# A change to a kernel

A Trainium2 kernel in raw Bass for eight cores. Each change is traced through the code before it is run; then its result is given, and at the end why.

## The inputs

From the reference program:

~~~python
D_MODEL = 1024
BATCH = 16
SEQ = 2048
DEPTH = 1
GRID_W = 64
HEAD_DIM = 64
N_Q_HEADS = 8
N_KV_HEADS = 2
Q_PER_KV = N_Q_HEADS // N_KV_HEADS
ATTN_WIDTH = N_Q_HEADS * HEAD_DIM
KV_WIDTH = N_KV_HEADS * HEAD_DIM
LRU_WIDTH = D_MODEL - ATTN_WIDTH
LRU_BLOCKS = 8
LRU_BLOCK = LRU_WIDTH // LRU_BLOCKS
CONV_WIDTH = 4
LRU_C = 8.0
D_MIX = ATTN_WIDTH + LRU_WIDTH
D_IN = ATTN_WIDTH + 2 * KV_WIDTH + 2 * LRU_WIDTH
D_FF = -(-8 * D_MODEL // (3 * 256)) * 256
Q_BLOCK = 128
ROPE_THETA = 10000.0
EPS = 1e-6
kernel_name = "hymba_attn_rglru_hybrid_encoder"
def setup_inputs(seed: int = 0) -> dict:
    key = jax.random.key(seed)
    ks = jax.random.split(key, 24)
    f32 = jnp.float32
    def nrm(k, shape, fan_in, extra=1.0):
        return jax.random.normal(k, shape, f32) * (fan_in ** -0.5) * extra
    def gain(k, shape):
        return 1.0 + 0.02 * jax.random.normal(k, shape, f32)
    def bias(k, shape):
        return 0.02 * jax.random.normal(k, shape, f32)
    res_scale = (2.0 * DEPTH) ** -0.5
    x = jax.random.normal(ks[0], (BATCH, SEQ, D_MODEL), f32)
    norm_mix = gain(ks[1], (DEPTH, D_MODEL))
    w_in = nrm(ks[2], (DEPTH, D_MODEL, D_IN), D_MODEL)
    q_norm = gain(ks[3], (DEPTH, HEAD_DIM))
    k_norm = gain(ks[4], (DEPTH, HEAD_DIM))
    conv_w = nrm(ks[5], (DEPTH, CONV_WIDTH, LRU_WIDTH), CONV_WIDTH)
    conv_b = bias(ks[6], (DEPTH, LRU_WIDTH))
    w_rgate = nrm(ks[7], (DEPTH, 2, LRU_BLOCKS, LRU_BLOCK, LRU_BLOCK), LRU_BLOCK)
    b_rgate = bias(ks[8], (DEPTH, 2, LRU_WIDTH))
    w_igate = nrm(ks[9], (DEPTH, 2, LRU_BLOCKS, LRU_BLOCK, LRU_BLOCK), LRU_BLOCK)
    b_igate = bias(ks[10], (DEPTH, 2, LRU_WIDTH))
    a_pow_c = jax.random.uniform(ks[11], (DEPTH, 2, LRU_WIDTH), f32, 0.9, 0.999)
    a_base = a_pow_c ** (1.0 / LRU_C)
    lru_lambda = jnp.log(a_base) - jnp.log1p(-a_base)
    out_norm_attn = gain(ks[12], (DEPTH, ATTN_WIDTH))
    out_norm_lru = gain(ks[13], (DEPTH, LRU_WIDTH))
    w_out = nrm(ks[14], (DEPTH, D_MIX, D_MODEL), D_MIX, res_scale)
    norm_ffn = gain(ks[15], (DEPTH, D_MODEL))
    w_gate = nrm(ks[16], (DEPTH, D_MODEL, D_FF), D_MODEL)
    w_up = nrm(ks[17], (DEPTH, D_MODEL, D_FF), D_MODEL)
    w_down = nrm(ks[18], (DEPTH, D_FF, D_MODEL), D_FF, res_scale)
    return {"x": x, "norm_mix": norm_mix, "w_in": w_in, "q_norm": q_norm, "k_norm": k_norm,
            "conv_w": conv_w, "conv_b": conv_b, "w_rgate": w_rgate, "b_rgate": b_rgate,
            "w_igate": w_igate, "b_igate": b_igate, "lru_lambda": lru_lambda,
            "out_norm_attn": out_norm_attn, "out_norm_lru": out_norm_lru, "w_out": w_out,
            "norm_ffn": norm_ffn, "w_gate": w_gate, "w_up": w_up, "w_down": w_down}
~~~

## The kernel

This version passes the check below. Parts that the changes do not touch are left out, as marked.

~~~python
from contextlib import ExitStack
import numpy as np
import concourse.bass as bass
import concourse.mybir as mybir
from concourse.bass_utils import run_bass_kernel_spmd
F32 = mybir.dt.float32
BF16 = mybir.dt.bfloat16
ALU = mybir.AluOpType
AF = mybir.ActivationFunctionType
N_CORES = 8
S = 2048
NSEQ = 2
NT = NSEQ * S
D = 1024
DFF = 2816
NFC = DFF // 128
EPS = 1e-6
C_GMIX, C_GFFN, C_GQ, C_GK, C_GATT, C_GLRU = 0, 8, 16, 17, 18, 22
C_CW, C_CB, C_BR, C_BI, C_LAM, C_EPS, C_ONE = 26, 42, 46, 54, 62, 70, 71
V_HBR, V_HBI, V_C1, V_Q = 0, 8, 16, 32
FC_ORDER = (4, 5, 0, 1, 2, 3, 6, 7, 8, 9, 10, 11, 12, 13)
UNITS = ((0, 0), (1, 1), (0, 1), (1, 0))
NPB = 4
NQ = 2
NSTEP = 256
RING_EARLY, RING_MID, RING_LATE = (6, 4, 2), (10, 7, 2), (16, 11, 4)
MID, LATE = 4, 4
class Region:
    def __init__(self, arena, start, end):
        self.arena, self.start, self.end, self.ptr = arena, start, end, start
    def alloc(self, shape, dt):
        n = 1
        for s in shape[1:]:
            n *= s
        nbytes = n * (4 if dt == F32 else 2)
        nbytes_al = (nbytes + 31) // 32 * 32
        off = self.ptr
        assert off + nbytes_al <= self.end, (off, nbytes_al, self.end)
        self.ptr += nbytes_al
        v = self.arena[:, off // 2:(off + nbytes) // 2]
        if dt == F32:
            v = v.bitcast(F32)
        if len(shape) == 3:
            v = v.rearrange("p (a b) -> p a b", a=shape[1])
        if len(shape) == 4:
            v = v.rearrange("p (a b c) -> p a b c", a=shape[1], b=shape[2])
        return v
class Queue:
    def __init__(self, engine, rides):
        self.e, self.rides = engine, rides
        self.met = {}
        self.held = None
    def wait_ge(self, sem, value):
        if value <= 0 or self.met.get(sem.num, 0) >= value:
            return
        self.met[sem.num] = value
        if not self.rides:
            self.e.wait_ge(sem, value)
            return
        if self.held is not None:
            self.e.wait_ge(self.held[0], self.held[1])
        self.held = (sem, value)
    def at(self, ins):
        if self.held is not None:
            ins._wait_ge(self.held[0], self.held[1])
            self.held = None
        return ins
KINDS = {
    "xss": ("PE", 0.22), "pj": ("PE", 1.75), "qy": ("PE", 0.22), "qz": ("PE", 0.45), "score": ("PE", 0.36),
    "pv": ("PE", 0.8), "gate": ("PE", 0.22), "mss": ("PE", 0.22), "hss": ("PE", 0.22), "out": ("PE", 1.75),
    "gu": ("PE", 1.75), "dn": ("PE", 2.4),
    "xsq": ("ACT", 0.59), "xr": ("ACT", 1.35), "ev": ("ACT", 0.6), "qr": ("ACT", 1.35), "exp": ("ACT", 1.02),
    "tanh": ("ACT", 0.63), "decay": ("ACT", 1.1), "root": ("ACT", 1.1), "mr": ("ACT", 1.35), "hr": ("ACT", 1.35),
    "hsq": ("ACT", 0.59), "gt": ("ACT", 0.6),
    "u": ("DVE", 0.72), "qm": ("DVE", 1.42), "rot": ("DVE", 0.72), "o": ("DVE", 1.25),
    "sums": ("DVE", 0.3), "tap": ("DVE", 1.6), "gx": ("DVE", 1.6), "rx": ("DVE", 1.3), "scan": ("DVE", 2.45),
# ... lines 77 to 81 left out
    "cl": ("SP", 0.1), "zg": ("SP", 0.1), "lrs": ("SP", 0.1), "rec": ("SP", 0.1), "res": ("SP", 0.3),
    "attl": ("SP", 0.2),
}
RANK = {'xss': 0, 'pj': 6.5, 'qy': 1, 'qz': 2, 'score': 1, 'pv': 2.5, 'gate': 2, 'mss': 0.5, 'hss': 3.5, 'out': 4, 'gu': 8, 'dn': 5.5, 'xsq': 3, 'xr': 3.0, 'ev': 1, 'qr': 0, 'exp': 2, 'tanh': 2, 'decay': 4, 'root': 3, 'mr': 4, 'hr': 0.5, 'hsq': 3.5, 'gt': 2.0, 'u': 5.5, 'qm': 0, 'rot': 1, 'o': 1, 'sums': 3.0, 'tap': 5.5, 'gx': 2.5, 'rx': 3, 'scan': 0.5, 'lro': 6.5, 'att': 2.5, 'msq': 2, 'mnm': 0.5, 'ra': 0.5, 'hadd': 1, 'u2': 2, 'gs': 0, 'ff': 0, 'hd': 2, 'st': 0, 'tap0': 1.5, 'cast': 2.5, 'square': 0, 'both': 3.0, 'wcast': 1.5, 'hs': 3.5, 'x': 2, 'rope': 2, 'q': 0.5, 'sl': 0.5, 'os': 1.0, 'rs': 2, 'cl': 0, 'zg': 0, 'lrs': 3.5, 'rec': 1.5, 'res': 0, 'attl': 2.0}
KB = {"x": 512, "rope": 512, "q": 128, "os": 256, "sl": 16, "rs": 16, "cl": 512, "zg": 512, "lrs": 256, "rec": 512, "res": 2048,
      "attl": 512, "st": 256, "hs": 256, "wcast": 1024}
TABLES = {"xr": "L", "qr": "L", "mr": "L", "hr": "L", "exp": "EL", "decay": "EL", "tanh": "EG", "gt": "EG", "root": "Q"}
QK = (0, 2, 3, 4, 5)
PJ_ORDER = (0, 1, 2, 6, 3, 7, 4, 8, 5, 9, 10, 11, 12, 13)
EARLY = 54
LAG = 0.2
SWITCH = 1.3
KB_PER_US = 235.0
RELEASE_EARLY = 0.401
PACE = 3.208
C1_AT = ((0, 4), (0, 20), (1, 20), (2, 6))
def next_of(counts, item):
    counts[item[0]] = counts.get(item[0], 0) + 1
    return counts[item[0]] - 1
def all_items():
    of = {kind: [] for kind in KINDS}
    def add(*item):
        of[item[0]].append(item)
# ... lines 105 to 122 left out
        for kind in ("rec", "res", "hss", "hr"):
# ... lines 124 to 145 left out
    for s in range(NSEQ):
        for cc in range(4):
# ... lines 148 to 152 left out
            for n in range(4):
                for half in range(2):
                    for b in range(2):
                        add("gate", s, cc, n, half, b)
                        add("tanh", s, cc, n, half, b)
                for kind in ("gx", "decay", "square", "root", "rx", "scan"):
                    add(kind, s, cc, n)
        for n in range(16):
            add("q", s, n)
# ... lines 162 to 184 left out
def score_of(i):
    s, si = divmod(i, NSTEP)
    return ("score", s, si, 1) if i < EARLY else ("score", s, si - si % 2, 2)
def qk_item(kind, m):
    return (kind, m // 5, QK[m % 5])
def after(item):
    kind = item[0]
# ... lines 192 to 195 left out
        return [("rot", g - 2, 5), ("xsq", 0, 7)]
    if kind == "xsq":
        k = item[2]
        return [("pj", g - 1, XSQ_AT), ("x", g, k // 2), ("xss", g, k - 4) if k > 3 else ("xss", g - 1, k + 4)]
    if kind == "xss":
        return [("xsq",) + item[1:]]
    if kind == "xr":
# ... lines 203 to 207 left out
    if kind in ("ev", "qy", "qr", "qm", "qz", "rot", "st") and item[2] in QK:
# ... lines 209 to 235 left out
        before = [("exp",) + divmod(i - 1, NSTEP)] if i else []
# ... lines 237 to 258 left out
    if kind in ("cl", "tap0", "tap", "cast", "zg", "both", "lro", "lrs"):
        s, cc, h = item[1:4]
# ... lines 261 to 275 left out
        if kind == "lro":
            return [("zg", s, cc, h), ("both", s, cc, h), ("lrs",) + divmod(4 * s + cc - 1, 4) + (h,)]
        return [("lro", s, cc, h)]
    if kind in ("gate", "tanh", "gx", "decay", "square", "root", "rx", "scan"):
        s, cc, n = item[1:4]
        ci, (sm, h) = 4 * s + cc, UNITS[n]
        if kind == "gate":
# ... lines 283 to 285 left out
            return [("gate",) + item[1:]]
        if kind == "gx":
            return [("tanh", s, cc, n, 1, 1), ("tap", s, cc, h, 3)]
        if kind == "decay":
            return [("tanh", s, cc, n, 1, 1)]
        if kind == "square":
            return [("decay", s, cc, n), ("lrs" if n == 1 else "lro",) + divmod(ci - 1, 4) + (1,)]
        if kind == "root":
            held = n - n % (4 if s == 0 else 2) + (3 if s == 0 else 1)
            return [("square", s, cc, held)]
        if kind == "rx":
            return [("gx", s, cc, n), ("root", s, cc, n)]
        return [("rx", s, cc, n)]
    if kind == "rec":
        return [("lrs", g // 4, 3, 1), ("out", g - 1, 7)]
    if kind == "res":
# ... lines 302 to 310 left out
        before = [("msq", g, grp, j - 1)] if j else [("msq", g, 0, 3), ("mss", g, 0)] if grp else [("hadd", g - 1, 7), ("hss", g - 1)]
# ... lines 312 to 334 left out
        cast = [("wcast", "wu" if item[3] else "wg", min(item[2] // 2 | 1, 10))] if g == 0 else []
# ... lines 336 to 349 left out
def paced(i):
    n = int((i - PACE_FROM) / 2 * PACE / 16)
    if n < 0:
        return []
    g, fc = divmod(n, 34)
    return [("gu", g, min(fc, NFC - 1), 1)]
PACE_FROM = 125
MIX_RING, DOWN_RING = 6, 4
def to_mixer(of, known):
    goal = ("gu", 0, 0, 0)
    prior = {x: [p for p in after(x) if p in known] for x in known}
# ... lines 361 to 370 left out
        elif p not in seen:
# ... lines 372 to 383 left out
    at = {kind: 0 for kind in of}
# ... lines 385 to 389 left out
    free_at, owed, held, blockers = [0.0] * 8, 0, [], []
# ... lines 391 to 393 left out
        item = of[kind][at[kind]]
# ... lines 395 to 409 left out
        if kind in ("out", "gu") and len(tiles["out"]) >= MIX_RING:
            t = max(t, tiles["out"][-MIX_RING] + 4.0)
        if kind == "dn" and len(tiles["dn"]) >= DOWN_RING:
            t = max(t, tiles["dn"][-DOWN_RING] + 4.5)
# ... lines 414 to 418 left out
        for kind, items in of.items():
# ... lines 420 to 442 left out
        _, t, kind, tables = best
        item = of[kind][at[kind]]
        engine, cost = KINDS[kind]
# ... lines 446 to 453 left out
        if kind in KB:
# ... lines 455 to 471 left out
        if kind in ("out", "gu", "dn"):
            tiles["dn" if kind == "dn" else "out"].append(end)
# ... lines 474 to 484 left out
W_IN_AT = 12.0
W_IN_STEP = 1.9
LATER = {("out", "wcast"): 8.0, ("gu", "wcast"): 8.0, ("dn", "wcast"): 8.0, ("sums", "sl"): 6.0, ("sl", "os"): 4.0, ("rs", "sums"): 1.0, ("attl", "rs"): 3.0, ("att", "attl"): 2.0, ("lro", "zg"): 3.0, ("lro", "lrs"): 6.0, ("tap0", "cl"): 3.0, ("square", "lrs"): 5.0, ("o", "os"): 4.0}
CAST_ROOM = 5.197
CAST_AT = 54
CAST_STEP = -0.299
WORTH = 0.15
XSQ_AT = 6
SPARE = {'pj': 0, 'xss': 2, 'gate': 0}
AGE = 0.025
TAIL = 0.02
FEAR = 0.284
class Slots:
    def __init__(self):
        self.last = {}
        self.held = {}
    def free(self, allowed):
        return [b for b in allowed if b not in self.held.values()]
    def take(self, allowed, user, reader=None):
        slot = min(self.free(allowed), key=lambda b: self.last.get(b, (-1,))[0])
        before = self.last.get(slot, (-1, None))[1]
        self.last[slot] = (max([x[0] for x in self.last.values()], default=-1) + 1, user)
        if reader is not None:
            self.held[reader, user] = slot
        return slot, before
    def read(self, reader):
        for held in [x for x in self.held if x[0] == reader]:
            del self.held[held]
FREED_BY = {"qy": "qr", "qz": "rot", "mss": "mr", "hss": "hr", "out": "ra"}
def freed_by(item):
    kind = item[0]
# ... lines 516 to 526 left out
def bank_keys(item):
    kind = item[0]
    if kind == "xss":
        return [item[:2]] if item[2] == 0 else []
    if kind == "dn":
        return [item[:3]] if item[3] == 0 else []
    return [item] if kind in ("pj", "gate") or kind == "gu" or kind in FREED_BY else []
def frees(item):
    kind = item[0]
    if kind in ("xr", "qm", "qr", "rot", "tanh", "mr", "hr", "ra", "gs", "ff", "hd"):
        return [item]
    return [item] if kind == "ev" and item[2] not in QK else []
def place(plan):
    banks, bank_of, bank_before = Slots(), {}, {}
# ... lines 541 to 544 left out
    at = 0
    while at < len(plan):
        item = plan[at]
        kind = item[0]
# ... lines 549 to 571 left out
        if kind in ("out", "gu"):
# ... lines 573 to 588 left out
    def w_loads(ns):
        for n in ns:
            out.append(("wload", n))
            if n + 1 < len(w_slot) and w_before[n + 1] is None and w_slot[n + 1] >= RING_EARLY[0]:
                w_loads([n + 1])
    def d_loads(ns):
        for n in ns:
            out.append(("dload", n))
            if n + 1 < len(d_slot) and d_before[n + 1] is None and d_slot[n + 1] >= RING_EARLY[1]:
                d_loads([n + 1])
    d_no = 0
    for item in plan:
# ... lines 601 to 606 left out
        if item[0] in ("out", "gu"):
# ... lines 608 to 612 left out
def build():
    nc = bass.Bass("TRN2", target_bir_lowering=False)
    def din(name, shape):
        return nc.dram_tensor(name, list(shape), F32, kind="ExternalInput").ap()
    def scratch(name, shape, dt):
        return nc.dram_tensor(name, list(shape), dt, kind="Internal").ap()
# ... lines 619 to 627 left out
    rope = din("rope", [128, 2, S])
    outT = nc.dram_tensor("outT", [D, NT], F32, kind="ExternalOutput").ap()
# ... lines 630 to 642 left out
    plan, bank_of, bank_before, taken, w_no, w_tile, w_slot, w_before, d_slot, d_before = place(order_all())
    with ExitStack() as st:
        ARENA = 212832
        arena = st.enter_context(nc.sbuf_tensor("arena", [128, ARENA // 2], BF16))
        ps_all = st.enter_context(nc.psum_tensor("ps_all", [128, 4096], F32))[:]
        def bank(b, n=512):
            return ps_all[:, b * 512:b * 512 + n]
        RC0 = Region(arena, 0, 6144)
        PR = RC0.alloc([128, 72], F32)
        DV = RC0.alloc([128, 40], F32)
        cm_bf = RC0.alloc([128, 2, 128], BF16)
        Wg = RC0.alloc([128, 16, 128], BF16)
        ones_bf, blk_bf = cm_bf[:, 0, :], cm_bf[:, 1, :]
        RKV = Region(arena, RC0.ptr, RC0.ptr + 16384)
        kT, V = [], []
        for _ in range(2):
            kT.append(RKV.alloc([128, S], BF16))
            V.append(RKV.alloc([128, 16, 128], BF16))
        RB = Region(arena, RKV.end, RKV.end + 18944)
# ... lines 662 to 666 left out
        RCC = Region(arena, RB.end, RB.end + 71776)
        xlp = RCC.alloc([128, 1030], F32)
        xc = [RCC.alloc([128, 1024], F32) for _ in range(2)]
        xcb = [RCC.alloc([128, 1024], BF16) for _ in range(2)]
        us = [RCC.alloc([128, 1024], F32) for _ in UNITS]
        zg = RCC.alloc([128, 1024], F32)
        lro = [RCC.alloc([128, 1024], BF16), us[1].bitcast(BF16)[:, 0:1024]]
        ua, ut = [], []
        for n in range(4):
            if n == 2:
# ... lines 677 to 680 left out
        RA = Region(arena, AD0, ARENA)
        w_in_bf = RA.alloc([128, 14, 8, 128], BF16)
        xin = RA.alloc([128, 8, 512], F32)
        uT = [RA.alloc([128, 8, 512], BF16) for _ in range(2)]
        ropet = [RA.alloc([128, 2, 512], F32) for _ in range(2)]
        xsq = [RA.alloc([128, 512], BF16) for _ in range(4)]
        rb = RA.alloc([128, 512], F32)
        sqb = [RA.alloc([128, 512], BF16) for _ in range(NQ)]
        rsb = [RA.alloc([128, 512], F32) for _ in range(NQ)]
# ... lines 690 to 694 left out
        RD = Region(arena, AD0, ARENA)
# ... lines 696 to 703 left out
        hsq = [RD.alloc([128, 512], F32) for _ in range(2)]
# ... lines 705 to 708 left out
        RM = Region(arena, RB.start, RB.end)
        wr += [RM.alloc([128, 8, 128], BF16) for _ in range(RING_MID[0] - RING_EARLY[0])]
        wdb += [RM.alloc([128, NFC // 2, 128], BF16) for _ in range(RING_MID[1] - RING_EARLY[1])]
        RL = Region(arena, RCC.start, H1)
        wr += [RL.alloc([128, 8, 128], BF16) for _ in range(RING_LATE[0] - RING_MID[0])]
        wdb += [RL.alloc([128, NFC // 2, 128], BF16) for _ in range(RING_LATE[1] - RING_MID[1])]
        tg += [RL.alloc([128, 512], F32) for _ in range(RING_LATE[2] - RING_MID[2])]
        def col(t, c):
            return t[:, c:c + 1]
        def signal(name):
            return st.enter_context(nc.semaphore(name))
        landed = {}
        def landing(name):
            sem = signal(name)
            landed[sem.num] = [sem, 0]
            return sem
        def landings(name, n):
            return [landing("%s%d" % (name, i)) for i in range(n)]
        def starts(ins, sem):
            landed[sem.num][1] += 16
            return ins.then_inc(sem, 16)
# ... lines 730 to 735 left out
        xl_in, zg_in, lro_out = landing("xl_in"), landing("zg_in"), landings("lro_out", 2)
# ... lines 737 to 739 left out
        consts_v, consts_a, halo_set = signal("consts_v"), signal("consts_a"), signal("halo_set")
        x_sq, x_ss, x_rs, x_u = signal("x_sq"), signal("x_ss"), signal("x_rs"), signal("x_u")
        proj, v_out, staged = signal("proj"), signal("v_out"), signal("staged")
        q_sq, q_ss, q_rs, q_nm, q_pm, q_rt = (signal("q_" + n) for n in ("sq", "ss", "rs", "nm", "pm", "rt"))
        scored, exped, weighed, o_out, sum_all, sum_inv = (signal(n) for n in ("scored", "exped", "weighed", "o_out", "sum_all", "sum_inv"))
        tap0, taps, xc_bf = signal("tap0"), signal("taps"), signal("xc_bf")
        gated, tanhed, decayed, squared = signal("gated"), signal("tanhed"), signal("decayed"), signal("squared")
        gate_x, rooted, rooted_x, scanned = signal("gate_x"), signal("rooted"), signal("rooted_x"), signal("scanned")
        both_dirs, lro_set = signal("both_dirs"), signal("lro_set")
        at_scaled, v_chain, n_acc, n_ss, n_rs = (signal(n) for n in ("at_scaled", "v_chain", "n_acc", "n_ss", "n_rs"))
# ... lines 750 to 752 left out
        def qk_no(g, pos):
            return 5 * g + (0 if pos == 0 else pos - 1)
        def gate_no(s, cc, n, q, b):
            return 16 * (4 * s + cc) + 4 * n + 2 * q + b
        def released(key):
# ... lines 758 to 783 left out
        def pair(i):
            if i < EARLY:
                return 0, i
            return 2 * (i % 2), EARLY if i == EARLY else 0 if i == EARLY + 1 else i - 1
        def stored_q(s, j, qc):
            m = 4 * (4 * s + qc) + j
            return qst_out[m % 4], 16 * (m // 4 + 1)
        def stored_stg(s, c, j):
            m = 8 * (4 * s + c) + j
            return stg_out[m % 4], 16 * (m // 4 + 1)
# ... lines 794 to 797 left out
        def w_there(n):
            return wr_in[w_slot[n]], 16 * w_count[n]
        def d_there(n):
            return wd_in[d_slot[n]], 16 * d_count[n]
        def cast_rows(name, i):
            if name == "wo":
                rows = slice(i * 256, i * 256 + 256)
                return w_out[rows], wo_s[rows], wo_cast[0], 4
            if name == "wd":
                rows = slice(i * 128, i * 128 + 128)
                return w_down[rows], wd_s[rows], wd_cast[i // 2], 2
            rows = slice(i * 256, i * 256 + 256)
            sem, n = i // 2, 1 if i == 10 else 2
            return (w_gate[rows], wg_s[rows], wg_cast[sem], n) if name == "wg" else (w_up[rows], wu_s[rows], wu_cast[sem], n)
        def w_source(n):
            kind, g, i = w_tile[n][:3]
            name = "wo" if kind == "out" else "wu" if w_tile[n][3] else "wg"
            _, bf, sem, casts = cast_rows(name, i // 2)
            half = i % 2 * 128
            return bf[half:half + 128], sem, 16 * casts
        def d_source(n):
            oc, hf = n // 2 % 8, n % 2
            _, bf, sem, casts = cast_rows("wd", oc)
            return bf[:, hf * 1408:hf * 1408 + 1408], sem, 16 * casts
        def flat(buf):
            return buf.rearrange("p a b -> p (a b)")
        block = st.enter_context(nc.Block())
        @block.tensor
        def _(engine):
            q = Queue(engine, False)
            mm = engine.matmul
            def bank_free(key):
                before = bank_before[key]
                for sem, value in released(before) if before else ():
                    q.wait_ge(sem, value)
                return bank(bank_of[key])
            def attention_bank(b):
                for sem, value in released(taken[b]):
                    q.wait_ge(sem, value)
            for item in plan:
                kind = item[0]
                g = item[1] if len(item) > 1 else 0
                if kind == "xss":
                    k = item[2]
                    if k == 0:
                        q.wait_ge(cm_in, 32)
                        bank_free(("xss", g))
                    q.wait_ge(x_sq, 8 * g + k + 1)
                    mm(bank(bank_of[("xss", g)]), lhsT=ones_bf, rhs=xsq[k % 4], start=k == 0, stop=k == 7).then_inc(x_ss, 1)
                elif kind == "pj":
                    pos = item[2]
                    fc = FC_ORDER[pos]
# ... lines 850 to 954 left out
        def _(engine):
            q = Queue(engine, True)
            act = engine.activation
            def rstd(ss, count, no, out, done, scale):
                q.wait_ge(ss, count)
                q.at(act(out=out, in_=no, func=AF.Ln, bias=col(PR, C_EPS), scale=scale)).then_inc(done[0], 1)
                q.wait_ge(done[0], done[1])
                q.at(act(out=out, in_=out, func=AF.Exp, scale=-0.5)).then_inc(done[0], 1)
            for item in plan:
                kind = item[0]
                g = item[1] if len(item) > 1 else 0
                if kind == "consts":
                    q.wait_ge(prm_in, 16)
                    q.at(act(out=DV[:, V_C1:V_C1 + 8], in_=PR[:, C_LAM:C_LAM + 8], func=AF.Exp, scale=-1.0)).then_inc(consts_a, 1)
                    q.wait_ge(consts_a, 1)
                    q.at(act(out=DV[:, V_C1:V_C1 + 8], in_=DV[:, V_C1:V_C1 + 8], func=AF.Ln, bias=col(PR, C_ONE),
                             scale=1.0)).then_inc(consts_a, 1)
                elif kind == "xsq":
                    k = item[2]
                    q.wait_ge(x_ss, 8 * g + k - 3)
                    q.wait_ge(x_in[k // 2], 16 * (g + 1))
                    q.at(act(out=xsq[k % 4], in_=xin[:, k, :], func=AF.Square)).then_inc(x_sq, 1)
                elif kind == "xr":
                    q.wait_ge(x_u, 8 * g)
                    rstd(x_ss, 8 * g + 8, bank(bank_of[("xss", g)]), rb, (x_rs, 2 * g + 1), 1.0 / D)
                elif kind == "ev":
                    pos = item[2]
                    src = bank(bank_of[("pj",) + item[1:]])
                    if pos == 1:
                        s, c = divmod(g, 4)
                        q.wait_ge(proj, 14 * g + 2)
                        q.at(act(out=V[s][:, c * 4:c * 4 + 4, :], in_=src.rearrange("p (a b) -> p a b", a=4),
                                 func=AF.Copy)).then_inc(v_out, 1)
                    elif pos < 6:
                        m = qk_no(g, pos)
                        q.wait_ge(q_ss, m - NQ + 1)
                        q.wait_ge(proj, 14 * g + PJ_ORDER.index(pos) + 1)
                        q.at(act(out=sqb[m % NQ], in_=src, func=AF.Square)).then_inc(q_sq, 1)
                    else:
                        m = 8 * g + pos - 6
# ... lines 995 to 1001 left out
                elif kind == "exp":
                    i = NSTEP * g + item[2]
                    q.wait_ge(weighed, ((i - NPB) | 1) + 1)
                    q.wait_ge(scored, i + 1)
                    q.at(act(out=Pb[i % NPB], in_=bank(pair(i)[0], 1024), func=AF.Exp, scale=0.125)).then_inc(exped, 1)
                elif kind == "tanh":
                    s, cc, n, half, b = item[1:]
                    sm, h = UNITS[n]
                    ci, w = 4 * s + cc, n if s == 0 else n % 2
                    q.wait_ge(scanned, 4 * ci + n - 3 if s == 0 else 4 * ci + n - 1)
                    q.wait_ge(consts_v, 1)
                    dst, bc = ((ua[w], V_HBR), (ut[w], V_HBI))[b]
                    m = gate_no(s, cc, n, half, b)
                    q.wait_ge(gated, m + 1)
                    q.at(act(out=dst[:, half * 512:half * 512 + 512], in_=bank(bank_of[("gate",) + item[1:]]), func=AF.Tanh,
                             bias=col(DV, bc + sm * 4 + cc), scale=0.5)).then_inc(tanhed, 1)
                elif kind == "decay":
                    s, cc, n = item[1:]
                    w, c1 = n if s == 0 else n % 2, col(DV, V_C1 + UNITS[n][0] * 4 + cc)
                    q.wait_ge(consts_v, 2)
                    q.wait_ge(tanhed, gate_no(s, cc, n, 1, 1) + 1)
                    q.at(act(out=ua[w], in_=ua[w], func=AF.Exp, bias=c1, scale=c1)).then_inc(decayed, 1)
                elif kind == "root":
                    s, cc, n = item[1:]
                    q.wait_ge(consts_v, 3)
                    q.wait_ge(squared, 4 * (4 * s + cc) + n + 1)
                    q.at(act(out=us[n], in_=us[n], func=AF.Sqrt, bias=col(DV, V_Q), scale=-0.25)).then_inc(rooted, 1)
                elif kind == "mr":
                    z = 3 * g + item[2]
# ... lines 1031 to 1035 left out
                elif kind == "hsq":
# ... lines 1037 to 1040 left out
                    q.wait_ge(res_added, 8 * g + k + 1)
                    q.at(act(out=acc if k == 0 else hsq[k % 2], in_=hT[g % 2][:, k, :], func=AF.Square)).then_inc(h_sq, 1)
                elif kind == "hr":
                    z = 3 * g + 2
                    q.wait_ge(mx_nm, 8 * g + 8)
                    rstd(n_ss, z + 1, bank(bank_of[("hss", g)]), rf, (n_rs, 2 * z + 1), 1.0 / D)
                elif kind == "gt":
                    f = NFC * g + item[2]
                    late = g >= LATE
                    if late:
                        q.wait_ge(lro_set, 16)
                        q.wait_ge(lro_out[0], 128)
                        q.wait_ge(lro_out[1], 128)
                    q.wait_ge(ff_set, f - 3 if late and f >= NFC * LATE + 4 else f - 1)
                    q.wait_ge(w_used, w_no[("gu", g, item[2], 0)] + 1)
                    q.at(act(out=tg[f % (RING_LATE[2] if late else RING_EARLY[2])], in_=bank(bank_of[("gu", g, item[2], 0)]),
                             func=AF.Tanh, scale=0.5)).then_inc(g_tanh, 1)
        @block.vector
        def _(engine):
# ... lines 1060 to 1062 left out
            for item in plan:
                kind = item[0]
                g = item[1] if len(item) > 1 else 0
                if kind == "consts":
                    q.wait_ge(prm_in, 16)
                    q.at(engine.tensor_scalar(out=DV[:, V_HBR:V_HBR + 16], in0=PR[:, C_BR:C_BR + 16], scalar1=0.5,
                                              scalar2=None, op0=ALU.mult)).then_inc(consts_v, 1)
                    q.wait_ge(consts_a, 2)
                    q.at(engine.tensor_scalar(out=DV[:, V_C1:V_C1 + 8], in0=DV[:, V_C1:V_C1 + 8], scalar1=-4.0,
                                              scalar2=None, op0=ALU.mult)).then_inc(consts_v, 1)
                    engine.memset(DV[:, V_Q:V_Q + 1], 0.25).then_inc(consts_v, 1)
                    engine.memset(xlp[:, 0:1], 0.0).then_inc(halo_set, 1)
                    engine.memset(xlp[:, 1027:1029], 0.0).then_inc(halo_set, 1)
                elif kind == "u":
# ... lines 1077 to 1079 left out
                    q.at(stt(out=uT[g % 2][:, k, :], in0=xin[:, k, :], scalar=col(PR, C_GMIX + k), in1=rb,
                             op0=ALU.mult, op1=ALU.mult)).then_inc(x_u, 1)
                elif kind == "qm":
                    m = qk_no(g, item[2])
# ... lines 1084 to 1124 left out
                elif kind == "gx":
# ... lines 1126 to 1128 left out
                    q.wait_ge(tanhed, gate_no(s, cc, n, 1, 1) + 1)
                    q.at(stt(out=ut[w], in0=ut[w], scalar=1.0, in1=xc[h], op0=ALU.add, op1=ALU.mult)).then_inc(gate_x, 1)
                elif kind == "rx":
                    s, cc, n = item[1:]
                    w, m = n if s == 0 else n % 2, 4 * (4 * s + cc) + n
                    q.wait_ge(gate_x, m + 1)
                    q.wait_ge(rooted, m + 1)
                    q.at(tt(out=ut[w], in0=ut[w], in1=us[n], op=ALU.mult)).then_inc(rooted_x, 1)
                elif kind == "scan":
                    s, cc, n = item[1:]
# ... lines 1139 to 1142 left out
                    if n >= 2:
                        prev = us[UNITS.index((sm, 1 - h))]
                        init = prev[:, 0:1] if sm else prev[:, 1023:1024]
                        q.wait_ge(scanned, 4 * (4 * s + cc) + UNITS.index((sm, 1 - h)) + 1)
                    q.wait_ge(rooted_x, m + 1)
                    q.at(engine.tensor_tensor_scan(out=us[n][:, rev], data0=ua[w][:, rev], data1=ut[w][:, rev], initial=init,
                                                   op0=ALU.mult, op1=ALU.add)).then_inc(scanned, 1)
                elif kind == "lro":
                    s, cc, h = item[1:]
                    v = 2 * (4 * s + cc) + h
                    q.wait_ge(lro_out[h], 16 * (4 * s + cc))
                    q.wait_ge(zg_in, 16 * (v + 1))
                    q.wait_ge(both_dirs, v + 1)
                    q.at(tt(out=lro[h], in0=us[UNITS.index((0, h))], in1=zg, op=ALU.mult)).then_inc(lro_set, 1)
                elif kind == "att":
                    j = item[2]
                    a = 4 * g + j
                    q.wait_ge(w_used, w_no[("out", g - 1, 7)] + 1 if g else 0)
                    q.wait_ge(at_in[a % 2], 48 * (a // 2 + 1))
                    q.at(tt(out=mx[:, j, :], in0=ar[a % 2], in1=rr[a % 2], op=ALU.mult)).then_inc(at_scaled, 1)
                elif kind == "msq":
                    grp, j = item[2:]
# ... lines 1165 to 1171 left out
                    q.wait_ge(v_chain, chain)
                    q.at(tt(out=hsq[j % 2] if j else acc, in0=mx[:, k, :], in1=mx[:, k, :], op=ALU.mult)).then_inc(v_chain, 1)
                    chain += 1
                    if j:
# ... lines 1176 to 1224 left out
        def mixer_space(q):
            q.wait_ge(proj, 112)
            q.wait_ge(q_rt, 40)
            for b in range(4):
                q.wait_ge(stg_out[b], 256)
                q.wait_ge(qst_out[b], 128)
        def attention_space(q):
            q.wait_ge(weighed, 512)
            q.wait_ge(o_out, 64)
            for b in range(2):
                q.wait_ge(osb_out[b], 256)
                q.wait_ge(sum_out[b], 512)
                q.wait_ge(rs_out[b], 64)
        def recurrence_space(q):
            q.wait_ge(lro_set, 16)
            q.wait_ge(lro_out[0], 128)
            q.wait_ge(lro_out[1], 128)
        @block.gpsimd
        def _(engine):
            q = Queue(engine, True)
            for item in plan:
# ... lines 1246 to 1269 left out
                elif kind == "tap0":
# ... lines 1271 to 1275 left out
                    q.at(engine.tensor_scalar(out=xc[h], in0=xlp[:, 2 * h:2 * h + 1024], scalar1=col(PR, C_CW + cc * 4),
                                              scalar2=col(PR, C_CB + cc), op0=ALU.mult, op1=ALU.add)).then_inc(tap0, 1)
                elif kind == "cast":
                    s, cc, h = item[1:]
                    v = 2 * (4 * s + cc) + h
                    q.wait_ge(gated, 16 * (4 * s + cc))
                    q.wait_ge(taps, 3 * v + 3)
                    q.at(engine.tensor_copy(out=xcb[h], in_=xc[h])).then_inc(xc_bf, 1)
                elif kind == "square":
                    s, cc, n = item[1:]
                    w, ci = n if s == 0 else n % 2, 4 * s + cc
                    q.wait_ge(lro_set, 2 * ci)
                    q.wait_ge(lro_out[1], 16 * ci if n == 1 else 0)
                    q.wait_ge(decayed, 4 * ci + n + 1)
                    q.at(engine.tensor_tensor(out=us[n], in0=ua[w], in1=ua[w], op=ALU.mult)).then_inc(squared, 1)
                elif kind == "both":
                    s, cc, h = item[1:]
                    a, b = UNITS.index((0, h)), UNITS.index((1, h))
                    q.wait_ge(scanned, 4 * (4 * s + cc) + 4)
                    q.at(engine.tensor_tensor(out=us[a], in0=us[a], in1=us[b], op=ALU.add)).then_inc(both_dirs, 1)
                elif kind == "wcast":
                    src, dst, sem, _ = cast_rows(item[1], item[2])
# ... lines 1298 to 1304 left out
        def _(engine):
            q = Queue(engine, True)
            for item in plan:
# ... lines 1308 to 1361 left out
                elif kind == "zg":
                    s, cc, h = item[1:]
                    v = 2 * (4 * s + cc) + h
                    q.wait_ge(lro_set, v)
                    for c in (2 * h, 2 * h + 1):
                        q.wait_ge(*stored_stg(s, c, 4 + cc))
                    starts(q.at(engine.dma_start(out=zg, in_=gl_d[s][cc, :, h * 1024:h * 1024 + 1024])), zg_in)
                elif kind == "lrs":
                    s, cc, h = item[1:]
                    v = 2 * (4 * s + cc) + h
                    q.wait_ge(lro_set, v + 1)
                    starts(q.at(engine.dma_start(out=lr_d[s][2 * h:2 * h + 2, :, cc, :].rearrange("t p c -> p t c"),
                                                 in_=lro[h].rearrange("p (t c) -> p t c", t=2))), lro_out[h])
                elif kind == "rec":
                    s, c = divmod(g, 4)
                    if g == 0:
                        mixer_space(q)
                    q.wait_ge(w_used, w_no[("out", g - 1, 7)] + 1 if g else 0)
                    q.wait_ge(lro_out[0], 64 * (s + 1))
                    q.wait_ge(lro_out[1], 64 * (s + 1))
                    starts(q.at(engine.dma_start(out=mx[:, 4:8, :], in_=lr_d[s][c])), lr_in)
                elif kind == "res":
                    s, c = divmod(g, 4)
                    t0 = s * S + c * 512
                    if g == 0:
                        mixer_space(q)
                    q.wait_ge(lro_set, 8 if g == 1 else 0)
                    q.wait_ge(h_out[g % 2], 128 * (g // 2))
                    for k in range(0, 8, 2):
# ... lines 1391 to 1432 left out
def _host_consts():
    rows = S // 64
    row = np.repeat(np.arange(rows, dtype=np.float32), 64)
    colp = np.tile(np.arange(64, dtype=np.float32), rows)
# ... lines 1437 to 1445 left out
    rope = np.zeros((128, 2, S), np.float32)
# ... lines 1447 to 1457 left out
def _tiles(w, nk):
    n = w.shape[1] // 128
    return np.ascontiguousarray(w.reshape(nk, 128, n, 128).transpose(2, 1, 0, 3))
def kernel(x, norm_mix, w_in, q_norm, k_norm, conv_w, conv_b, w_rgate, b_rgate,
# ... lines 1462 to 1465 left out
    B = x.shape[0]
    assert B == N_CORES * NSEQ
    rope, cm = _host_consts()
# ... lines 1469 to 1476 left out
    prm[:, 16] = np.tile(np.asarray(q_norm, f32)[0], 2)
    prm[:, 17] = np.tile(np.asarray(k_norm, f32)[0], 2)
# ... lines 1479 to 1481 left out
    for cc in range(4):
# ... lines 1483 to 1491 left out
        for cc in range(4):
# ... lines 1493 to 1514 left out
    res = run_bass_kernel_spmd(nc, in_maps, core_ids=list(range(N_CORES)))
# ... lines 1516 to 1521 left out
~~~

## The check

Each version is built for the chip and then run in the instruction-level simulator with its race detector on. The run must end, and the outputs must be finite and agree with the reference within bounds. A version can fail by a data race, a semaphore race, a deadlock, NaN or inf, wrong values, a read of memory that it has not written, or a refusal by the build. The simulator fills memory that was never written with NaN and refuses most reads of bytes that still belong to an earlier tile. The race detector takes semaphore waits and drains, with what follows from them, as order. Queue order serves between TensorE's matmuls and transposes, except in the row-tile case below; on another engine it does not order a compute instruction's write after an earlier compute instruction's read, whatever the distance. It also counts as data races, when nothing orders them, two engines on one PSUM bank and 32-partition quadrant, reads included; two matmuls from different row tiles of one tiling mode into one bank and quadrant; and two Pool instructions in which different Q7 cores both read or both write the same 16 partitions, the cores being counted from each operand's start partition. A wait on an engine's compute instruction covers its earlier compute instructions. Most reads of SBUF or PSUM bytes last written under another tensor's name are refused, padding included.

## Change 1, to the kernel above

~~~diff
--- before.py
+++ after.py
@@ -17,7 +17,7 @@
 EPS = 1e-6
 C_GMIX, C_GFFN, C_GQ, C_GK, C_GATT, C_GLRU = 0, 8, 16, 17, 18, 22
 C_CW, C_CB, C_BR, C_BI, C_LAM, C_EPS, C_ONE = 26, 42, 46, 54, 62, 70, 71
-V_HBR, V_HBI, V_C1, V_Q = 0, 8, 16, 32
+V_HBR, V_HBI, V_C1, V_C2, V_Q = 0, 8, 16, 24, 32
 FC_ORDER = (4, 5, 0, 1, 2, 3, 6, 7, 8, 9, 10, 11, 12, 13)
 UNITS = ((0, 0), (1, 1), (0, 1), (1, 0))
 NPB = 4
@@ -70,7 +70,7 @@
     "pv": ("PE", 0.8), "gate": ("PE", 0.22), "mss": ("PE", 0.22), "hss": ("PE", 0.22), "out": ("PE", 1.75),
     "gu": ("PE", 1.75), "dn": ("PE", 2.4),
     "xsq": ("ACT", 0.59), "xr": ("ACT", 1.35), "ev": ("ACT", 0.6), "qr": ("ACT", 1.35), "exp": ("ACT", 1.02),
-    "tanh": ("ACT", 0.63), "decay": ("ACT", 1.1), "root": ("ACT", 1.1), "mr": ("ACT", 1.35), "hr": ("ACT", 1.35),
+    "tanh": ("ACT", 0.63), "sqe": ("ACT", 1.15), "decay": ("ACT", 1.1), "root": ("ACT", 1.1), "mr": ("ACT", 1.35), "hr": ("ACT", 1.35),
     "hsq": ("ACT", 0.59), "gt": ("ACT", 0.6),
     "u": ("DVE", 0.72), "qm": ("DVE", 1.42), "rot": ("DVE", 0.72), "o": ("DVE", 1.25),
     "sums": ("DVE", 0.3), "tap": ("DVE", 1.6), "gx": ("DVE", 1.6), "rx": ("DVE", 1.3), "scan": ("DVE", 2.45),
@@ -82,10 +82,10 @@
     "cl": ("SP", 0.1), "zg": ("SP", 0.1), "lrs": ("SP", 0.1), "rec": ("SP", 0.1), "res": ("SP", 0.3),
     "attl": ("SP", 0.2),
 }
-RANK = {'xss': 0, 'pj': 6.5, 'qy': 1, 'qz': 2, 'score': 1, 'pv': 2.5, 'gate': 2, 'mss': 0.5, 'hss': 3.5, 'out': 4, 'gu': 8, 'dn': 5.5, 'xsq': 3, 'xr': 3.0, 'ev': 1, 'qr': 0, 'exp': 2, 'tanh': 2, 'decay': 4, 'root': 3, 'mr': 4, 'hr': 0.5, 'hsq': 3.5, 'gt': 2.0, 'u': 5.5, 'qm': 0, 'rot': 1, 'o': 1, 'sums': 3.0, 'tap': 5.5, 'gx': 2.5, 'rx': 3, 'scan': 0.5, 'lro': 6.5, 'att': 2.5, 'msq': 2, 'mnm': 0.5, 'ra': 0.5, 'hadd': 1, 'u2': 2, 'gs': 0, 'ff': 0, 'hd': 2, 'st': 0, 'tap0': 1.5, 'cast': 2.5, 'square': 0, 'both': 3.0, 'wcast': 1.5, 'hs': 3.5, 'x': 2, 'rope': 2, 'q': 0.5, 'sl': 0.5, 'os': 1.0, 'rs': 2, 'cl': 0, 'zg': 0, 'lrs': 3.5, 'rec': 1.5, 'res': 0, 'attl': 2.0}
+RANK = {'xss': 0, 'pj': 6.5, 'qy': 1, 'qz': 2, 'score': 1, 'pv': 2.5, 'gate': 2, 'mss': 0.5, 'hss': 3.5, 'out': 4, 'gu': 8, 'dn': 5.5, 'xsq': 3, 'xr': 3.0, 'ev': 1, 'qr': 0, 'exp': 2, 'tanh': 2, 'sqe': 4.0, 'decay': 4, 'root': 3, 'mr': 4, 'hr': 0.5, 'hsq': 3.5, 'gt': 2.0, 'u': 5.5, 'qm': 0, 'rot': 1, 'o': 1, 'sums': 3.0, 'tap': 5.5, 'gx': 2.5, 'rx': 3, 'scan': 0.5, 'lro': 6.5, 'att': 2.5, 'msq': 2, 'mnm': 0.5, 'ra': 0.5, 'hadd': 1, 'u2': 2, 'gs': 0, 'ff': 0, 'hd': 2, 'st': 0, 'tap0': 1.5, 'cast': 2.5, 'square': 0, 'both': 3.0, 'wcast': 1.5, 'hs': 3.5, 'x': 2, 'rope': 2, 'q': 0.5, 'sl': 0.5, 'os': 1.0, 'rs': 2, 'cl': 0, 'zg': 0, 'lrs': 3.5, 'rec': 1.5, 'res': 0, 'attl': 2.0}
 KB = {"x": 512, "rope": 512, "q": 128, "os": 256, "sl": 16, "rs": 16, "cl": 512, "zg": 512, "lrs": 256, "rec": 512, "res": 2048,
       "attl": 512, "st": 256, "hs": 256, "wcast": 1024}
-TABLES = {"xr": "L", "qr": "L", "mr": "L", "hr": "L", "exp": "EL", "decay": "EL", "tanh": "EG", "gt": "EG", "root": "Q"}
+TABLES = {"xr": "L", "qr": "L", "mr": "L", "hr": "L", "exp": "EL", "sqe": "EL", "decay": "EL", "tanh": "EG", "gt": "EG", "root": "Q"}
 QK = (0, 2, 3, 4, 5)
 PJ_ORDER = (0, 1, 2, 6, 3, 7, 4, 8, 5, 9, 10, 11, 12, 13)
 EARLY = 54
@@ -155,7 +155,7 @@
                     for b in range(2):
                         add("gate", s, cc, n, half, b)
                         add("tanh", s, cc, n, half, b)
-                for kind in ("gx", "decay", "square", "root", "rx", "scan"):
+                for kind in ("gx", "decay", "square" if s else "sqe", "root", "rx", "scan"):
                     add(kind, s, cc, n)
         for n in range(16):
             add("q", s, n)
@@ -196,7 +196,7 @@
         return [("rot", g - 2, 5), ("xsq", 0, 7)]
     if kind == "xsq":
         k = item[2]
-        return [("pj", g - 1, XSQ_AT), ("x", g, k // 2), ("xss", g, k - 4) if k > 3 else ("xss", g - 1, k + 4)]
+        return [("pj", g - 1, XSQ_AT), ("x", g, k // 2), ("xss", g, k - 3) if k > 2 else ("xss", g - 1, k + 5)]
     if kind == "xss":
         return [("xsq",) + item[1:]]
     if kind == "xr":
@@ -276,7 +276,7 @@
         if kind == "lro":
             return [("zg", s, cc, h), ("both", s, cc, h), ("lrs",) + divmod(4 * s + cc - 1, 4) + (h,)]
         return [("lro", s, cc, h)]
-    if kind in ("gate", "tanh", "gx", "decay", "square", "root", "rx", "scan"):
+    if kind in ("gate", "tanh", "gx", "sqe", "decay", "square", "root", "rx", "scan"):
         s, cc, n = item[1:4]
         ci, (sm, h) = 4 * s + cc, UNITS[n]
         if kind == "gate":
@@ -286,13 +286,15 @@
             return [("gate",) + item[1:]]
         if kind == "gx":
             return [("tanh", s, cc, n, 1, 1), ("tap", s, cc, h, 3)]
+        if kind == "sqe":
+            return [("tanh", s, cc, n, 1, 1), ("lro",) + divmod(ci - 1, 4) + (1,)]
         if kind == "decay":
-            return [("tanh", s, cc, n, 1, 1)]
+            return [("tanh", s, cc, n, 1, 1) if s else ("sqe", s, cc, n)]
         if kind == "square":
-            return [("decay", s, cc, n), ("lrs" if n == 1 else "lro",) + divmod(ci - 1, 4) + (1,)]
+            return [("decay", s, cc, n), ("lrs" if n == 1 and s else "lro",) + divmod(ci - 1, 4) + (1,)]
         if kind == "root":
             held = n - n % (4 if s == 0 else 2) + (3 if s == 0 else 1)
-            return [("square", s, cc, held)]
+            return [("square" if s else "sqe", s, cc, held)]
         if kind == "rx":
             return [("gx", s, cc, n), ("root", s, cc, n)]
         return [("rx", s, cc, n)]
@@ -670,7 +672,7 @@
         xcb = [RCC.alloc([128, 1024], BF16) for _ in range(2)]
         us = [RCC.alloc([128, 1024], F32) for _ in UNITS]
         zg = RCC.alloc([128, 1024], F32)
-        lro = [RCC.alloc([128, 1024], BF16), us[1].bitcast(BF16)[:, 0:1024]]
+        lro_0 = RCC.alloc([128, 1024], BF16)
         ua, ut = [], []
         for n in range(4):
             if n == 2:
@@ -681,9 +683,10 @@
         RA = Region(arena, AD0, ARENA)
         w_in_bf = RA.alloc([128, 14, 8, 128], BF16)
         xin = RA.alloc([128, 8, 512], F32)
+        lro_1 = RA.alloc([128, 1024], BF16)
         uT = [RA.alloc([128, 8, 512], BF16) for _ in range(2)]
         ropet = [RA.alloc([128, 2, 512], F32) for _ in range(2)]
-        xsq = [RA.alloc([128, 512], BF16) for _ in range(4)]
+        xsq = [RA.alloc([128, 512], BF16) for _ in range(3)]
         rb = RA.alloc([128, 512], F32)
         sqb = [RA.alloc([128, 512], BF16) for _ in range(NQ)]
         rsb = [RA.alloc([128, 512], F32) for _ in range(NQ)]
@@ -713,6 +716,8 @@
         wr += [RL.alloc([128, 8, 128], BF16) for _ in range(RING_LATE[0] - RING_MID[0])]
         wdb += [RL.alloc([128, NFC // 2, 128], BF16) for _ in range(RING_LATE[1] - RING_MID[1])]
         tg += [RL.alloc([128, 512], F32) for _ in range(RING_LATE[2] - RING_MID[2])]
+        def lro(s, h):
+            return lro_0 if h == 0 else us[1].bitcast(BF16)[:, 0:1024] if s else lro_1
         def col(t, c):
             return t[:, c:c + 1]
         def signal(name):
@@ -743,7 +748,8 @@
         q_sq, q_ss, q_rs, q_nm, q_pm, q_rt = (signal("q_" + n) for n in ("sq", "ss", "rs", "nm", "pm", "rt"))
         scored, exped, weighed, o_out, sum_all, sum_inv = (signal(n) for n in ("scored", "exped", "weighed", "o_out", "sum_all", "sum_inv"))
         tap0, taps, xc_bf = signal("tap0"), signal("taps"), signal("xc_bf")
-        gated, tanhed, decayed, squared = signal("gated"), signal("tanhed"), signal("decayed"), signal("squared")
+        gated, tanhed, decayed = signal("gated"), signal("tanhed"), signal("decayed")
+        squared, sq_exped = signal("squared"), signal("sq_exped")
         gate_x, rooted, rooted_x, scanned = signal("gate_x"), signal("rooted"), signal("rooted_x"), signal("scanned")
         both_dirs, lro_set = signal("both_dirs"), signal("lro_set")
         at_scaled, v_chain, n_acc, n_ss, n_rs = (signal(n) for n in ("at_scaled", "v_chain", "n_acc", "n_ss", "n_rs"))
@@ -843,7 +849,7 @@
                         q.wait_ge(cm_in, 32)
                         bank_free(("xss", g))
                     q.wait_ge(x_sq, 8 * g + k + 1)
-                    mm(bank(bank_of[("xss", g)]), lhsT=ones_bf, rhs=xsq[k % 4], start=k == 0, stop=k == 7).then_inc(x_ss, 1)
+                    mm(bank(bank_of[("xss", g)]), lhsT=ones_bf, rhs=xsq[(8 * g + k) % 3], start=k == 0, stop=k == 7).then_inc(x_ss, 1)
                 elif kind == "pj":
                     pos = item[2]
                     fc = FC_ORDER[pos]
@@ -971,9 +977,9 @@
                              scale=1.0)).then_inc(consts_a, 1)
                 elif kind == "xsq":
                     k = item[2]
-                    q.wait_ge(x_ss, 8 * g + k - 3)
+                    q.wait_ge(x_ss, 8 * g + k - 2)
                     q.wait_ge(x_in[k // 2], 16 * (g + 1))
-                    q.at(act(out=xsq[k % 4], in_=xin[:, k, :], func=AF.Square)).then_inc(x_sq, 1)
+                    q.at(act(out=xsq[(8 * g + k) % 3], in_=xin[:, k, :], func=AF.Square)).then_inc(x_sq, 1)
                 elif kind == "xr":
                     q.wait_ge(x_u, 8 * g)
                     rstd(x_ss, 8 * g + 8, bank(bank_of[("xss", g)]), rb, (x_rs, 2 * g + 1), 1.0 / D)
@@ -1015,16 +1021,24 @@
                     q.wait_ge(gated, m + 1)
                     q.at(act(out=dst[:, half * 512:half * 512 + 512], in_=bank(bank_of[("gate",) + item[1:]]), func=AF.Tanh,
                              bias=col(DV, bc + sm * 4 + cc), scale=0.5)).then_inc(tanhed, 1)
+                elif kind == "sqe":
+                    s, cc, n = item[1:]
+                    c2 = col(DV, V_C2 + UNITS[n][0] * 4 + cc)
+                    q.wait_ge(consts_v, 2)
+                    q.wait_ge(lro_set, 2 * cc)
+                    q.wait_ge(tanhed, gate_no(s, cc, n, 1, 1) + 1)
+                    q.at(act(out=us[n], in_=ua[n], func=AF.Exp, bias=c2, scale=c2)).then_inc(sq_exped, 1)
                 elif kind == "decay":
                     s, cc, n = item[1:]
                     w, c1 = n if s == 0 else n % 2, col(DV, V_C1 + UNITS[n][0] * 4 + cc)
-                    q.wait_ge(consts_v, 2)
+                    q.wait_ge(consts_v, 3)
                     q.wait_ge(tanhed, gate_no(s, cc, n, 1, 1) + 1)
+                    q.wait_ge(sq_exped, 4 * cc + n + 1 if s == 0 else 0)
                     q.at(act(out=ua[w], in_=ua[w], func=AF.Exp, bias=c1, scale=c1)).then_inc(decayed, 1)
                 elif kind == "root":
                     s, cc, n = item[1:]
-                    q.wait_ge(consts_v, 3)
-                    q.wait_ge(squared, 4 * (4 * s + cc) + n + 1)
+                    q.wait_ge(consts_v, 4)
+                    q.wait_ge(squared if s else sq_exped, 4 * cc + n + 1)
                     q.at(act(out=us[n], in_=us[n], func=AF.Sqrt, bias=col(DV, V_Q), scale=-0.25)).then_inc(rooted, 1)
                 elif kind == "mr":
                     z = 3 * g + item[2]
@@ -1068,6 +1082,9 @@
                     q.at(engine.tensor_scalar(out=DV[:, V_HBR:V_HBR + 16], in0=PR[:, C_BR:C_BR + 16], scalar1=0.5,
                                               scalar2=None, op0=ALU.mult)).then_inc(consts_v, 1)
                     q.wait_ge(consts_a, 2)
+                    q.at(engine.tensor_scalar(out=DV[:, V_C2:V_C2 + 8], in0=DV[:, V_C1:V_C1 + 8], scalar1=-8.0,
+                                              scalar2=None, op0=ALU.mult)).then_inc(consts_v, 1)
+                    q.wait_ge(consts_v, 2)
                     q.at(engine.tensor_scalar(out=DV[:, V_C1:V_C1 + 8], in0=DV[:, V_C1:V_C1 + 8], scalar1=-4.0,
                                               scalar2=None, op0=ALU.mult)).then_inc(consts_v, 1)
                     engine.memset(DV[:, V_Q:V_Q + 1], 0.25).then_inc(consts_v, 1)
@@ -1153,7 +1170,7 @@
                     q.wait_ge(lro_out[h], 16 * (4 * s + cc))
                     q.wait_ge(zg_in, 16 * (v + 1))
                     q.wait_ge(both_dirs, v + 1)
-                    q.at(tt(out=lro[h], in0=us[UNITS.index((0, h))], in1=zg, op=ALU.mult)).then_inc(lro_set, 1)
+                    q.at(tt(out=lro(s, h), in0=us[UNITS.index((0, h))], in1=zg, op=ALU.mult)).then_inc(lro_set, 1)
                 elif kind == "att":
                     j = item[2]
                     a = 4 * g + j
@@ -1285,7 +1302,7 @@
                     s, cc, n = item[1:]
                     w, ci = n if s == 0 else n % 2, 4 * s + cc
                     q.wait_ge(lro_set, 2 * ci)
-                    q.wait_ge(lro_out[1], 16 * ci if n == 1 else 0)
+                    q.wait_ge(lro_out[1], 16 * ci if n == 1 and s else 0)
                     q.wait_ge(decayed, 4 * ci + n + 1)
                     q.at(engine.tensor_tensor(out=us[n], in0=ua[w], in1=ua[w], op=ALU.mult)).then_inc(squared, 1)
                 elif kind == "both":
@@ -1371,7 +1388,7 @@
                     v = 2 * (4 * s + cc) + h
                     q.wait_ge(lro_set, v + 1)
                     starts(q.at(engine.dma_start(out=lr_d[s][2 * h:2 * h + 2, :, cc, :].rearrange("t p c -> p t c"),
-                                                 in_=lro[h].rearrange("p (t c) -> p t c", t=2))), lro_out[h])
+                                                 in_=lro(s, h).rearrange("p (t c) -> p t c", t=2))), lro_out[h])
                 elif kind == "rec":
                     s, c = divmod(g, 4)
                     if g == 0:
~~~

### Trace

1. The hunks in order.
 - `V_C2` takes `DV` columns 24 to 31.
 - `KINDS`, `RANK` and `TABLES` gain `sqe` on ACT.
 - `add` lists `sqe` instead of `square` for s = 0.
 - `after` changes for `xsq`, `sqe`, `decay`, `square` and `root`.
 - `lro` splits into `lro_0` (in RCC), `lro_1` (in RA, 2048 bytes) and, for s = 1, the `us[1]` view.
 - `xsq` goes from four slots to three, indexed by `(8 * g + k) % 3`, with a new wait.
 - A semaphore `sq_exped` is added.
 - ACT gains `sqe`; the waits of `decay` and `root` change.
 - DVE setup gains one `tensor_scalar`, so `consts_v` ends at 4.
 - `lro` and `lrs` use the new buffer choice, and the `lro_out[1]` wait of `square` changes.

2. Constants. `DV` has 40 columns. `V_C1` covers 16 to 23, `V_C2` 24 to 31, and `V_Q` is 32, so nothing overlaps. DVE increments `consts_v` in this order: half biases 1, C2 2, C1 3, 0.25 memset 4. C2 reads C1's log after `consts_a >= 2`. The in-place C1 write then follows `q.wait_ge(consts_v, 2)`, which closes the write after read. ACT waits are 2 for `sqe`, 3 for `decay`, 4 for `root` and 1 for `tanh`. Each matches its producer, and one engine makes all the increments.

3. Arithmetic. Let L = ln(1 + e^-lambda). Then c1 = -4L and c2 = -8L. `decay` gives a = exp(c1 + c1·t). `sqe` gives exp(c2 + c2·t) = a². `root` then takes sqrt(0.25 - 0.25·a²), the same value as from `square`. At most a² is 1, reached only by rounding, and the root's argument is the same kind of difference as before. `scale` and `bias` as [128,1] operands are the form that `decay` already uses, and the Trainium skill's ScalarE page allows a per-partition pointer for each.

4. Ring of three `xsq` slots. For g = 0, k = 0, 1, 2 the wait is -2, -1, 0 and is skipped. At k = 3, slot 0 needs matmul 0, and the wait is `x_ss >= 1`. At g = 0, k = 7, number 7 uses slot 1, last used by number 4, and the wait is 5. At g = 1, k = 0, number 8 uses slot 2, last used by 5, and the wait is 6. At g = 7, k = 7, number 63 uses slot 0, last used by 60, and the wait is 61. PE reads with the same index. In `after`, k = 0 maps to ("xss", g-1, 5), k = 2 to 7, and k = 3 to ("xss", g, 0). All agree, with no cycle.

5. `sqe` writing `us[n]`. At cc = 0 it writes first. At cc = 1 it waits `lro_set >= 2`, so both halves of chunk 0 have been multiplied. Each `lro` waited on `both_dirs`, and each `both` on `scanned`, so scans, carries and reads of `us` are done. Does the `us[1]` DMA still need a wait, as `square` had? In s = 0, `lrs` reads `lro_1`, not `us[1]`, so the dropped `lro_out[1]` wait has no object.

6. `decay` in place on `ua`. `sqe(0, cc, n)` increments `sq_exped` to 4cc + n + 1, and `decay` waits for that number, so read precedes write. The next `tanh` on `ua[n]` waits for the scan of the previous chunk. For s = 1 the added wait value is 0 and is skipped.

7. `squared` now counts only s = 1: the first is 1, the last 16. `root` waits 4cc + n + 1, so 1 for (1, 0, 0) and 16 for (1, 3, 3). For s = 0 `sq_exped` gives 1 to 16 the same way. `square` at ci = 4 waits `lro_set >= 8` and, at n = 1, `lro_out[1] >= 64`; four s = 0 transfers of 16 give it.

8. Does `scan` still follow `decay`? Earlier the chain was decayed, squared, rooted, `rooted_x`. For s = 0 `root` waits only on `sq_exped`, and `rx` and `scan` name no `decayed` in the printed lines; lines 1139 to 1142 are left out. The chain therefore holds only if `decay(0, cc, n)` stands before `root(0, cc, n)` on ACT. A wait on `root` then covers it, since the Trainium skill calls ScalarE strict FIFO and the check lets a wait on a compute instruction cover earlier compute instructions of the engine. `after` for `root` names `sqe` number 3 only, so the dependency list does not force this.

9. Plan order for that pair. `root` at n = 0 needs all four `sqe`. `decay` n is open as soon as `sqe` n ends. `decay` shares "EL" with `sqe` and `exp`, while `root` needs "Q" with `SWITCH = 1.3`. `RANK` is 4 against 3. On table cost the four decays tend to go first, though the choosing lines of `order_all` and `to_mixer` are left out, so this stays likely but not shown. A late `decay` would be a write of `ua` unordered with the scan's read.

10. `lro_1` within s = 0. `lro` waits `lro_out[1] >= 16·cc` before rewriting it, and `lrs` waits `lro_set >= v + 1`. The first write is DVE's, before the first read. For s = 1, `us[1]` is taken after `both_dirs`, which has read it.

11. `lro_1` against RD, which also starts at `AD0`. It begins 28672 + 16384 = 45056 bytes in. `mixer_space` waits on `proj`, `q_rt`, `stg_out` and `qst_out`, and names no `lro_out`. `rec` 0 waits `lro_out >= 64` on both, which covers anything after it. Lines 696 to 703 are left out, so which RD buffer lies there cannot be formed. A buffer first written through `out` or later is covered by `rec`; one written by `res` 0 or a first weight load would rest on SP's plan order relative to `rec` 0.

12. Space. RA gains 2048 and loses 1024. The printed buffers up to `rsb` add up to 28672 + 16384 + 2048 + 16384 + 8192 + 3072 + 2048 + 2048 + 4096 = 82944. Lines 690 to 694 and the exact `AD0` are missing, so the total cannot be formed. Shrinking `xsq` reads as making the room.

13. Weighing. Rings, counters, constants and the `us` and `ua` hazards close. Two places rest on unseen lines: `decay` before `root` in ACT order, and the RD buffer over `lro_1`. Either would be a data race, and neither is shown to occur. The riskiest new access is the scan's read of `ua` after `decay`; it closes through `root`'s `rooted` increment, given ACT order by table. A pass is forecast, with a data race as the alternative.

Verdict before the run: it passes the check (chance of passing: 60 in 100).

### Result

The version failed with a data race.

~~~text
RaceCondition: Single-core race (core 0)
WRITE(arena) without proper synchronization with prior op READ(arena) which is DVE instruction #209, but this WRITE is only synchronized with DVE instructions through #202.
Prior Instruction I-14848 : DVE TensorScalarPtr wait:S[rooted_x]>=6 out=[dt.float32@arena_set+16247:[[53208, 128], [-1, 1024]]] in=[dt.float32@arena_set+22903:[[53208, 128], [-1, 1024]], 0, dt.float32@arena_set+23927:[[53208, 128], [-1, 1024]]] op0=AluOpType.mult reverse0=False op1=AluOpType.add reverse1=False apply_transpose=False is_tensor_scalar_addr=False is_scalar_tensor_tensor=True is_tensor_tensor_scan=True negate_second_output=False  update:S[scanned]++1
Current Instruction I-13079 : ACT Activation out=[dt.float32@arena_set+21880:[[53208, 128], [1, 1024]]] in=[dt.float32@arena_set+21880:[[53208, 128], [1, 1024]], dt.float32@arena_set+92:[[53208, 128], [1, 1]], dt.float32@arena_set+92:[[53208, 128], [1, 1]], 0] func=ActivationFunctionType.Exp  update:S[decayed]++1
~~~

## Trying a fix

Steps 8 and 9 found it. `wait:S[rooted_x]>=6` marks `scan(0, 1, 1)`. Column 92 is `V_C1` for `cc = 0`, so the write at 21880 is `decay(0, 0, 1)` on `ua[1]`, a chunk late. `root` must list `decay` number `held`.

~~~diff
--- before.py
+++ after.py
@@ -295,5 +295,5 @@
         if kind == "root":
             held = n - n % (4 if s == 0 else 2) + (3 if s == 0 else 1)
-            return [("square" if s else "sqe", s, cc, held)]
+            return [("square" if s else "decay", s, cc, held)]
         if kind == "rx":
             return [("gx", s, cc, n), ("root", s, cc, n)]
~~~

Every first-sequence `root` now follows all four decays on ACT, so `rooted` and `rooted_x` cover the write before `scan` reads. `decay` already lists `sqe`, so there is no cycle, and no count or space changes. The plan is reordered. The remaining risk is a buffer of RD over `lro_1`, whose first write may not wait for the last read through `lro_out[1]`. A pass is more likely than not. Chance of passing: 77 in 100.

The patched version passed the check.

The run confirms that planning each `root` after its chunk's decays ends the race; nothing ran on a chip. This cures the fault, since the write then precedes `rooted`. `root` 0 gives up going ahead of `decay` 3, an order the kernel had before the change through `square`. "Column 92" is wrong: 92 is a float32 offset in the arena; `DV` starts at 72, so the column is 20. A wait on `decayed` with an `after` entry at `scan` is another place.

## Why change 1 failed

A wait on `rooted` covers `decay` only where ACT has `decay` first; that is the check's rule that a wait on an engine's compute instruction covers its earlier compute instructions. Before the change `square` forced it for s = 0: it waited for `decayed`, and `root` waited for `squared`. A chip would compute wrong values too: scans take undecayed values, and the Trainium skill's overview says that engines synchronize only through semaphores.

The trace in hindsight. Step 8 found the lost edge, and step 9 talked it away: "On table cost the four decays tend to go first". That was a guess about cost, and no printed `after` entry made an s = 0 item of another kind depend on `decay`, so nothing shown stopped it being put off. Step 13 then counted the `ua` hazards as closed and named `rooted` as the closing line, although it closes only if ACT has `decay` first.

Step 6 closed too early as well: the next `tanh` waits for the scan of the previous chunk, but that scan no longer implied the previous `decay`, so `tanh` could overwrite `ua[n]` before `decay` ran. The patched version's plan order mends this too.

Step 11's suspicion, `lro_1` under RD, rests on lines that the patched version keeps, and its run reported no race there. The sums and the ring counts hold.

To carry over. When a change moves one consumer off a semaphore chain, list each other operand whose order that chain carried, here the scan's `ua`, and require for each a plan edge and a wait, either on its producer or, for a compute producer, on a compute instruction that the plan forces to come later on the same engine; a likely issue order from a cost-driven planner does not replace them.
